# A change to a kernel

A Trainium2 kernel in raw Bass. Each change is traced through the code before it is run; then its result is given, and at the end why.

## The inputs

From the reference program:

~~~python
D_MODEL = 1024
BATCH = 1
SEQ = 1024
DEPTH = 1
GLA_HEADS = 4
GLA_V = D_MODEL // 2
GLA_DV = GLA_V // GLA_HEADS
GLA_DK = GLA_DV // 2
GLA_QK = GLA_HEADS * GLA_DK
GLA_GATE_RANK = 16
GLA_GATE_NORMALIZER = 16.0
HGRN_HEADS = 4
HGRN_V = D_MODEL - GLA_V
HGRN_DV = HGRN_V // HGRN_HEADS
HGRN_DK = 128
HGRN_K = HGRN_HEADS * HGRN_DK
MIX_WIDTH = GLA_V + HGRN_V
CHUNK = 64
D_FF = 4 * D_MODEL
N_MOD = 6
EPS = 1e-6
IN_SPLITS = (GLA_QK, GLA_QK, GLA_V, GLA_GATE_RANK, GLA_V,
             HGRN_K, HGRN_K, HGRN_V, HGRN_V)
IN_WIDTH = sum(IN_SPLITS)
IN_OFFSETS = [int(o) for o in np.cumsum(IN_SPLITS)[:-1]]
kernel_name = "hymba_style_gla_hgrn2_adaln_layer"
_drawn_inputs = setup_inputs
def setup_inputs(seed: int = 0) -> dict:
    key = jax.random.key(seed)
    ks = jax.random.split(key, 14)
    nrm = jax.random.normal
    f32 = jnp.float32
    return {
        "x": nrm(ks[0], (BATCH, SEQ, D_MODEL), f32),
        "c": nrm(ks[1], (BATCH, D_MODEL), f32),
        "w_ada": nrm(ks[2], (DEPTH, D_MODEL, N_MOD * D_MODEL), f32) * (D_MODEL ** -0.5),
        "b_ada": nrm(ks[3], (DEPTH, N_MOD * D_MODEL), f32) * 0.02,
        "w_in": nrm(ks[4], (DEPTH, D_MODEL, IN_WIDTH), f32) * (D_MODEL ** -0.5),
        "gla_gate_w2": nrm(ks[5], (DEPTH, GLA_GATE_RANK, GLA_QK), f32) * (GLA_GATE_RANK ** -0.5),
        "gla_gate_b2": nrm(ks[6], (DEPTH, GLA_QK), f32) * 0.02,
        "gla_norm_g": 1.0 + 0.02 * nrm(ks[7], (DEPTH, GLA_DV), f32),
        "hgrn_lb_logits": nrm(ks[8], (DEPTH + 1, HGRN_K), f32) * 0.1,
        "hgrn_norm_g": 1.0 + 0.02 * nrm(ks[9], (DEPTH, HGRN_DV), f32),
        "w_out": nrm(ks[10], (DEPTH, MIX_WIDTH, D_MODEL), f32) * (MIX_WIDTH ** -0.5),
        "w_mlp1": nrm(ks[11], (DEPTH, D_MODEL, D_FF), f32) * (D_MODEL ** -0.5),
        "w_mlp2": nrm(ks[12], (DEPTH, D_FF, D_MODEL), f32) * (D_FF ** -0.5),
        "final_norm_g": 1.0 + 0.02 * nrm(ks[13], (D_MODEL,), f32),
    }
def setup_inputs(seed=0):
    import zlib
    import numpy as np
    out = dict(_drawn_inputs(seed))
    spreads = {}
    factors = {'gla_gate_b2': 8.0,
     'gla_norm_g': 8.0,
     'hgrn_lb_logits': 8.0,
     'hgrn_norm_g': 8.0,
     'final_norm_g': 2.838}
    for name, (base, spread) in spreads.items():
        noise = np.random.default_rng([zlib.crc32(name.encode()), seed]).standard_normal(out[name].shape)
        drawn = base * np.exp(spread * noise) if base else spread * noise
        out[name] = __import__('jax').numpy.asarray(drawn.astype(out[name].dtype))
    for name, factor in factors.items():
        out[name] = (out[name] * factor).astype(out[name].dtype)
    return out
~~~

## The kernel

This version passes the check below. Parts that the changes do not touch are left out, as marked.

~~~python
from contextlib import ExitStack
import concourse.bass as bass
from concourse import mybir
F32 = mybir.dt.float32
F32R = mybir.dt.float32r
U8 = mybir.dt.uint8
U32 = mybir.dt.uint32
ACT = mybir.ActivationFunctionType
ALU = mybir.AluOpType
P = 128
D = 1024
T = 1024
KT = D // P
HALF = T // 2
# ... lines 15 to 17 left out
DFF = 4 * D
EPS = 1e-6
NORMALIZER = 16.0
GQ, GK, GV, GLR, GG, HQ, HF, HI, HG = 0, 256, 512, 1024, 1040, 1552, 2064, 2576, 3088
RANK = 16
U_OUT = 29
U_MLP = 37
OUT_HALVES = 2 * KT
KH = KT // 2
P1, P2, P3, P4, P5, P6, P7 = range(7)
# ... lines 28 to 31 left out
RING = 7
PLAIN = 16
PER_GROUP = 14
UP_GROUPS = DFF // 512
MLP_GROUPS = 2 * UP_GROUPS
LAST = MLP_GROUPS - 1
PRODUCTS = PLAIN + PER_GROUP * (MLP_GROUPS - 1)
BLOCK_ORDER = (3, 0, 1, 2)
def order_of(g):
    return LAST_ORDER if g == LAST else MID_ORDER
def product_at(n):
    if n < PLAIN:
        return 0, 7 + 4 * (n // 8) + n % 4, n // 4 % 2
    g, pos = divmod(n - PLAIN, PER_GROUP)
    return g + 1, order_of(g + 1)[pos // 2], pos % 2
# ... lines 47 to 49 left out
    half, r = divmod(prod - 7, 4)
    return half, r // 2, r % 2
def low_by_vector(n):
    g, prod, _ = product_at(n)
    return 1 <= g < UP_GROUPS and prod in (P5, P7, P6, P3)
LOW_NUMBER = [sum(low_by_vector(m) == low_by_vector(n) for m in range(n + 1)) for n in range(PRODUCTS)]
DOWN = number_of(UP_GROUPS, P1, 0)
def first_loaded(n):
# ... lines 58 to 67 stand in the diff
FIRST_LOW = [what for n in range(PRODUCTS) for what in first_low_at(n)]
def sum_number(g, kind, x):
    if g == LAST:
        at = {"S3": 2 * x, "S2": 2 * x + 1, "S1": 4 + x, "S4": 6 + x}[kind]
    else:
        at = {"S1": x, "S3": 2 + 2 * x, "S2": 3 + 2 * x, "S4": 6 + x}[kind]
    return 8 * (g - 1) + at + 1
def operand_number(fill, prod):
    return (P5, P7, P6, P4).index(prod) + 1 if fill == 0 else 4 + 7 * (fill - 1) + MID_ORDER.index(prod) + 1
def fills_after(n):
    g, prod, x = product_at(n)
    return x == 1 and g > UP_GROUPS and g % 2 == 1 and g < LAST
# ... lines 80 to 115 left out
def before(kind, gi):
    if kind == "v":
        return (0, 2, 6)[gi] if isinstance(gi, int) and gi < 3 else 10 + 2 * (gi - 3)
    if kind == "k":
        return 0 if isinstance(gi, int) and gi < 1 else 2 * (gi - 1)
    if kind == "z":
        return 2 * gi
    if kind == "ada":
        return (4, 8, 8)[gi] if isinstance(gi, int) and gi < 3 else 12
    if kind == "split":
        return (0, 0, 2)[gi] if isinstance(gi, int) and gi < 3 else 4 + 2 * (gi - 3)
    if kind == "up":
        return (0, 0, 8)[gi] if isinstance(gi, int) and gi < 3 else 16 + 4 * (gi - 3)
    if kind == "chunks":
        return (0, 0, 30)[gi] if isinstance(gi, int) and gi < 3 else 60 + 15 * (gi - 3)
    return (0, 0, 4)[gi] if isinstance(gi, int) and gi < 3 else 8 + 2 * (gi - 3)
# ... lines 132 to 144 left out
def hybrid_layer(nc, x, c, w_ada, b_ada, w_in, gate_w2, gate_b2, gla_g, lb_logits, hgrn_g, w_out, w1, w2,
                 final_g, out):
    steps = {name: attention_steps(*kinds) for name, kinds in GROUPS.items()}
    with ExitStack() as ctx:
        sem = lambda name: ctx.enter_context(nc.semaphore(name))
        bank = lambda name: ctx.enter_context(nc.psum_tensor(name, [P, HALF], F32))
        def at(name, kb, shape, dt=F32):
            return nc.alloc_sbuf_tensor_at(name, shape, dt, offset=int((17 + kb) * 1024))
        xT = at("xT", 0, [P, KT, T])
# ... lines 154 to 160 left out
        h_half = [at(f"h_half{i}", kb, [P, KT, HALF]) for i, kb in enumerate((128, 64))]
        quarter = [[at(f"quarter{x}{i}", 144 + 2 * (4 * x + i), [P, KH, P]) for i in range(4)] for x in range(2)]
        wr_hi = [at(f"wr_hi{i}", 160 + 4 * i + (0.5 if i == 6 else 0), [P, KH, P], F32R) for i in range(RING)]
        wr_lo = [at(f"wr_lo{i}", 162 + 4 * i + (0.5 if i == 6 else 0), [P, KH, P], F32R) for i in range(RING)]
        wr_full = [at(f"wr_full{i}", 162 + 4 * i + (0.5 if i == 6 else 0), [P, KH, P]) for i in range(RING)]
        hid = [{i: at(f"hid{x}{i}", 2 * (8 * x + n), [P, HALF]) for n, i in
# ... lines 167 to 190 left out
        raw = [at(f"raw{i}", 160 + 4 * i, [P, KT, P]) for i in range(2)]
        w_hi = [at(f"w_hi{i}", 168 + 4 * i, [P, KT, P], F32R) for i in range(2)]
        w_lo = [at(f"w_lo{i}", 176 + 4 * i, [P, KT, P], F32R) for i in range(2)]
        state = at("state", 184, [P, NC + 1, P])
        vT = [at(f"vT{i}", 184.5 + 4 * i, [P, T]) for i in range(2)]
        squares = at("squares", 184.5, [P, 4, HALF])
        k_nat = at("k_nat", 192.5, [P, 4, P])
        t0 = at("t0", 194.5, [P, T])
# ... lines 199 to 204 stand in the diff
        ones_r = at("ones", 202.5, [P, P], F32R)
        ones = ones_r[:, :].bitcast(F32)
        ident = at("ident", 203, [P, P])
        causal = at("causal", 203.5, [P, P])
        carry = at("carry", 204, [P, T], U8)
        w2s = at("w2s", 205, [RANK, 2 * P])
        mod = at("mod", 206, [P, 48])
# ... lines 212 to 220 left out
        SB = [bank(f"small_bank{i}") for i in range(4)]
# ... lines 222 to 228 left out
        squares2, sum2, rms_ready = sem("squares2"), sem("sum2"), sem("rms_ready")
# ... lines 230 to 233 left out
        whi_ready, wlo_ready, wlo_out = sem("whi_ready"), sem("wlo_ready"), sem("wlo_out")
        unit_filled = [sem(f"unit_filled{half}") for half in range(2)]
        unit_read = [sem(f"unit_read{half}") for half in range(2)]
        filled = {k: sem(f"{k}_filled") for k in ("rows", "x", "stat", "ada", "z", "v", "k", "sc", "up", "o", "ss", "y")}
# ... lines 238 to 250 left out
        h_scaled, h_high, h_low, t_full, gap_ready = (sem("h_scaled"), sem("h_high"), sem("h_low"), sem("t_full"),
# ... lines 252 to 254 left out
        quarter_loaded = [[sem(f"quarter_loaded{x}{i}") for i in range(4)] for x in range(2)]
        w_sum, wr_hi_ready, prod_done = sem("w_sum"), sem("wr_hi_ready"), sem("prod_done")
# ... lines 257 to 262 left out
        hid_ready = {i: sem(f"hid_ready{i}") for i in op_place}
# ... lines 264 to 267 left out
        def tok(t, half):
            return t[:, half * HALF:(half + 1) * HALF]
        def row(t, k):
            return t[:, k] if isinstance(k, int) else t[:, bass.ds(k, 1)].rearrange("p a b -> p (a b)")
        def col(t, j):
            return t[:, j:j + 1] if isinstance(j, int) else t[:, bass.ds(j, 1)]
# ... lines 274 to 279 left out
        def reads(prev, p, gi):
            if p[0] == "up":
                return before("chunks", gi) + chunks_after(prev, p[1])
            return before(p[0], gi) + p[4] + 1
        def tile_of(g, x, mi):
            return 4 * (g % 2) + 2 * x + mi
        def place_of(g, x):
            return (g // 2 if g < UP_GROUPS else BLOCK_ORDER[(g - UP_GROUPS) // 2]), 2 * (g % 2) + x
        MB = [[UB[2], UB[1], UB[0], UB[3]], [SB[0], SB[3], SB[1], SB[2]]]
# ... lines 289 to 291 left out
                half, mi, _ = plain_of(prod)
                return MB[x][PLAIN_BANK[mi, half]][:, :]
            return MB[x][BANK[prod]][:, :]
        def nth(g, x, prod=None):
# ... lines 296 to 301 stand in the diff
            return KH * (1 - n // 4 % 2) + 2 * (n // 8) + n // 2 % 2
        def h_place(half, k):
            return (((P1, P2), (P6, P3))[half][k // KH], k % KH)
        def groups(e, group):
            group("P0", 0, None)
            group("P1", 1, None)
# ... lines 308 to 316 left out
        def split_source(n):
            g, prod, x = product_at(n)
            if prod >= 7:
                return quarter[x][(prod - 7) % 4][:, :, :]
            i = {P1: 0, P2: 1, P4: 3, P6: 0}.get(prod)
            return (wr_full[n % RING] if i is None else quarter[x][i])[:, :, :]
# ... lines 323 to 327 left out
        def _(sp):
            def load_x(t):
                if t >= 4:
                    sp.wait_ge(filled["x"], 2 * (t - 3))
# ... lines 332 to 390 left out
            def load_quarter(g, pr, i):
# ... lines 392 to 407 left out
                else:
                    kb, m = place_of(g, pr)[0], tile_of(g, pr, mi)
                    src = w2[0, kb * D:(kb + 1) * D, m * P:(m + 1) * P].rearrange("(k two p) m -> two p k m", p=P, two=2)[kh]
                sp.dma_start(quarter[pr][i][:, :, :], src).then_inc(quarter_loaded[pr][i], 16)
            def store_hidden(g, pr, i):
                sp.wait_ge(hid_ready[i], nth(g, pr))
                kb, j = place_of(g, pr)
                sp.dma_start(hid_dram[kb, i, :, j, :], hid[pr][i][:, :]).then_inc(staged[i], 16)
            def load_operand(g, i):
                sp.wait_ge(prod_done, number_of(g, i, 1) + 1)
                kb = BLOCK_ORDER[(g + 1 - UP_GROUPS) // 2]
# ... lines 419 to 510 left out
        def _(pool):
# ... lines 512 to 569 left out
            def hidden_sums(n):
                g, prod, x = product_at(n)
                if g < UP_GROUPS and (prod == P3 or prod >= 7 and plain_of(prod) == (1, 1, 1)):
                    pool.wait_ge(hid_ready[P3], nth(g, x))
                    pool.wait_ge(b12_ready, nth(g, x))
                    if g:
                        pool.wait_ge(staged[P7], 32 * g)
                    else:
                        pool.wait_ge(x_spilled, 32)
                    pool.tensor_tensor(hid[x][P7][:, :], hid[x][P3][:, :], hid[x]["B12"][:, :], ALU.subtract
                                       ).then_inc(hid_ready[P7], 1)
                if g < UP_GROUPS and (prod == P4 or prod >= 7 and plain_of(prod) == (1, 1, 1)):
                    pool.wait_ge(hid_ready[P2], nth(g, x))
                    pool.wait_ge(hid_ready[P6], nth(g, x))
                    if g:
                        pool.wait_ge(staged[P4], 32 * g)
                    pool.tensor_tensor(hid[x][P4][:, :], hid[x][P2][:, :], hid[x][P6][:, :], ALU.subtract
                                       ).then_inc(hid_ready[P4], 1)
            for n in range(RING):
                low_weights(n)
            for n in range(PRODUCTS):
                if n + RING < PRODUCTS:
                    low_weights(n + RING)
                if n >= 1:
                    hidden_sums(n - 1)
        @block.scalar
        def _(act):
            def high(u, slot, loads):
                act.wait_ge(raw_loaded[slot], 16 * loads)
                if not isinstance(u, int) or u >= 2:
                    act.wait_ge(unit_filled[1], u - 1)
                act.activation(w_hi[slot][:, :, :], raw[slot][:, :, :], ACT.Copy).then_inc(whi_ready, 1)
            def high_of(u):
                high(u, u % 2, u // 2 + 1)
            def high_out(v):
# ... lines 605 to 614 stand in the diff
                act.activation(col(misc, j), one, func)
            def modulate(dst, k, half, shift, scale):
                act.activation(tok(dst[:, k], half), tok(dst[:, k], half), ACT.Identity, bias=col(mod, shift + k),
                               scale=col(mod, scale + k)).then_inc(modulated, 1)
# ... lines 619 to 627 left out
            act.activation(cond_t, cols[:, R_C:R_C + 8], ACT.Tanh, scale=0.5).then_inc(cond_ready, 1)
            act.wait_ge(setup, 3)
            act.activation(lb_e, lb_e, ACT.Exp).then_inc(lb_exp, 1)
# ... lines 631 to 635 left out
            act.activation(x_stat[:, :], x_stat[:, :], ACT.Sqrt, bias=eps, scale=1.0 / D).then_inc(x_rms, 1)
            high_of(0)
            for half in range(2):
                act.wait_ge(filled["stat"], half + 1)
                act.activation(tok(t0, half), SB[2 + half][:, :], ACT.Copy).then_inc(rms_ready, 1)
# ... lines 641 to 658 left out
            def group(name, gi, h):
# ... lines 660 to 679 left out
                def read_out(slot):
                    logs, splits = [], []
                    for p in s[slot]:
# ... lines 683 to 698 left out
                        elif kind == "o":
# ... lines 700 to 706 left out
                            act.activation(tok(row(mixed, head), half), src, ACT.Copy).then_inc(read["o"], 1)
# ... lines 708 to 715 left out
                    for which, n in splits:
                        act.wait_ge(o_squared, n + 1)
                        act.activation(sq_hi[:, which, :], stat[:, which, :], ACT.Copy).then_inc(sq_hi_ready, 1)
                    for which, n in logs:
                        act.wait_ge(read["ss"], n + 1)
                        act.activation(stat[:, which, :], stat[:, which, :], ACT.Exp, scale=-0.5).then_inc(o_rms, 1)
                if own == "G":
# ... lines 723 to 728 left out
                    for idx, (j, half) in enumerate(BY_HALVES):
                        if idx != 2:
                            read_out(4 + idx)
                        act.wait_ge(gated, 6 if idx < 2 else 5 + idx)
# ... lines 733 to 744 stand in the diff
                        if k >= 6:
                            act.wait_ge(gated, k + 3)
                        high_tile(mixed, a_hi, 1, k)
                    return
                sc = 1.0 / NORMALIZER if own == "P" else 1.0
                read_out(0)
                if own == "P":
# ... lines 752 to 756 left out
                    act.activation(t0[:, :], t0[:, :], ACT.Exp, scale=-1.0).then_inc(z_exp, 1)
                    act.wait_ge(z_exp, gi + 1)
                    act.activation(t0[:, :], t0[:, :], ACT.Ln, bias=one).then_inc(z_ln, 1)
                    read_out(1)
                else:
# ... lines 762 to 769 left out
                    act.activation(t0[:, :], t0[:, :], ACT.Ln).then_inc(log_a, 1)
# ... lines 771 to 775 left out
                act.activation(q_rel[:, :], t0[:, :], ACT.Exp, scale=sc).then_inc(e_q, 1)
                act.activation(k_rel[:, :], t0[:, :], ACT.Exp, scale=-sc).then_inc(e_k, 1)
                finished("k")
                act.wait_ge(d_last, gi + 1)
                act.activation(k_end[:, :], t0[:, :], ACT.Exp, scale=-sc).then_inc(e_end, 1)
# ... lines 781 to 787 left out
                act.activation(cum[:, :], cum[:, :], ACT.Exp, scale=sc).then_inc(e_cum, 1)
# ... lines 789 to 799 left out
                next_high(3)
            groups(act, group)
            def inverse_rms(half):
                act.wait_ge(filled["stat"], 2 + half + 1)
# ... lines 804 to 816 stand in the diff
                act.wait_ge(unit_read[half], out_done(v))
# ... lines 818 to 847 stand in the diff
            def high_first(i, part):
                if part is None:
                    act.wait_ge(op_loaded[i], 16)
                    act.activation(flat(op_hi[i][:, 0:2, :]), flat(op_full[i][:, 0:2, :]), ACT.Copy).then_inc(first_hi, 1)
                else:
                    act.wait_ge(hid_ready[i], nth(UP_GROUPS - 1, part))
                    act.wait_ge(prod_done, number_of(UP_GROUPS - 1, i, 1) + 1)
                    act.activation(op_hi[i][:, 2 + part, :], hid[part][i][:, :], ACT.Copy).then_inc(first_hi, 1)
# ... lines 856 to 865 left out
            def first_group(n):
# ... lines 867 to 870 left out
                act.wait_ge(prod_done, n + 1)
                act.wait_ge(x_spilled, 32)
                act.wait_ge(h_scaled, 2 * KT)
                act.activation(hid[x][kind][:, :], mlp_bank(x, prod), ACT.Relu).then_inc(bank_read[freed], 1)
                act.wait_ge(bank_read[freed], nth(0, x))
                act.activation(hid[x][kind][:, :], hid[x][kind][:, :], ACT.Square
                               ).then_inc(b12_ready if kind == "B12" else hid_ready[kind], 1)
            def up_product(n):
# ... lines 879 to 887 left out
                if prod == P2:
# ... lines 889 to 892 left out
                    act.wait_ge(bank_read[P2], nth(g, x))
                    act.activation(h[P1][:, :], h[P1][:, :], ACT.Square).then_inc(hid_ready[P1], 1)
            def hidden_of(n):
                g, prod, x = product_at(n)
                h = hid[x]
                if prod == P6:
                    act.wait_ge(bank_read[P6], nth(g, x))
# ... lines 900 to 903 left out
                if prod == P4:
                    act.wait_ge(bank_read[P4], nth(g, x))
                    relu_squared(h[P2][:, :], h[P2][:, :], hid_ready[P2])
            def first_operands(n):
# ... lines 908 to 910 left out
                if n == 7:
                    act.wait_ge(t_full, 1)
                    high_operand(P5)
# ... lines 914 to 916 left out
                if n == 15:
                    act.wait_ge(t_full, 3)
                    act.wait_ge(prod_done, 14 + 1)
                    high_operand(P6, h_half[0][:, 0:KH, :])
                if n == 18:
                    act.wait_ge(t_full, 4)
                    act.wait_ge(op_ready, operand_number(0, P6))
                    high_operand(P4)
# ... lines 925 to 940 stand in the diff
                        first_group(done)
                if 0 < g < UP_GROUPS:
# ... lines 943 to 948 stand in the diff
                    high_operand(prod)
            for t in range(TT + 1):
                if t < TT:
                    for j in range(2):
                        if t >= 2:
                            act.wait_ge(y_squared, 2 * t + j - 3)
                        act.wait_ge(filled["y"], 2 * t + j + 1)
                        act.activation(squares_end[:, 2 * (t % 2) + j, :], y_bank(t, j), ACT.Square, accum_out=fin[:, t, j:j + 1]
                                       ).then_inc(y_squared, 1)
                if t > 0:
                    act.wait_ge(y_sum, t)
                    act.activation(fin[:, t - 1, 3:4], fin[:, t - 1, 2:3], ACT.Sqrt, bias=eps, scale=1.0 / D
                                   ).then_inc(y_rms, 1)
        @block.tensor
        def _(pe):
            def product(out_ap, left, right, start=True, stop=True):
                return pe.matmul(out_ap, left, right, start=start, stop=stop)
            def half_unit(u, j, half, hi, lo, ready=None, tiles=range(KT)):
# ... lines 967 to 971 left out
                for k in tiles:
                    if ready:
                        ready(k, half)
                    wh, wl = w_hi[j % 2][:, k, :], w_lo[j % 2][:, k, :]
# ... lines 976 to 1099 left out
            def group(name, gi, h):
# ... lines 1101 to 1108 left out
                for jj in range(8):
# ... lines 1110 to 1116 left out
                    for p in steps[name][jj]:
# ... lines 1118 to 1120 left out
                        elif name == "P0":
                            kind, count = (("ada", 3), ("ada", 4), ("ada", 1), ("ada", 2))[b]
                            pe.wait_ge(read[kind], count)
                        else:
                            for kind in sorted(before_bank[b]):
                                pe.wait_ge(read[kind], before("chunks" if kind == "up" else kind, gi))
                        used[b] = p
                        if p[0] not in ("sc", "up", "o"):
                            step(prev, p, gi, u0)
                            continue
                        both.append(p)
                        if len(both) == (2 if prev == "P" or p[0] == "up" else 1):
                            {"sc": scores, "up": updates, "o": outputs}[p[0]](prev, both, gi)
                            both = []
# ... lines 1135 to 1141 stand in the diff
                    pe.wait_ge(unit_read[(v - 4) // KT], out_done(v - 4))
                else:
                    pe.wait_ge(unit_read[v // 2], U_OUT - 1 + v % 2)
                ready = split_ready(1) if m == 0 else None
# ... lines 1146 to 1152 stand in the diff
                    mm = product(dst, wl, ah, False, k == KT - 1)
                mm.then_inc(unit_filled[half], 1)
            for v in range(OUT_HALVES):
                out_unit(v)
                if v == KT:
                    pe.wait_ge(read["o"], before("o", 7))
                    pe.wait_ge(read["ss"], before("ss", 7))
                    pe.wait_ge(sum2, KT + 1)
                    token_sums(0)
            def last_sums():
                pe.wait_ge(sum2, OUT_HALVES)
                product(SB[3][:, :], ones[:, :], tok(t1, 1), True, False)
                pe.wait_ge(squares2, OUT_HALVES)
                product(SB[3][:, :], ones[:, :], squares[:, (OUT_HALVES - 1) % 4, :], False, True).then_inc(filled["stat"], 1)
            def mlp_product(n, tiles=range(KH)):
                g, prod, x = product_at(n)
                slot = n % RING
                dst = mlp_bank(x, prod)
                half, mi, kh = plain_of(prod) if prod >= 7 else (0, 0, 0)
                if tiles[0] == 0:
                    wait_low(pe, n)
                    if prod >= 7:
                        if n in (0, 2):
# ... lines 1176 to 1183 stand in the diff
                        pe.wait_ge(bank_read[P5], nth(g, x, P5))
                    elif prod == P4:
                        pe.wait_ge(bank_read[P7], nth(g, x, P7))
                    else:
                        pe.wait_ge(bank_read[{P1: P2, P5: P3, P7: P4, P6: P6}[prod]], nth(g - 1, x))
                    if x == 0 and g == 1 and prod in (P5, P7, P6, P4):
                        pe.wait_ge(op_ready, operand_number(0, prod))
                    if x == 0 and g == UP_GROUPS:
                        pe.wait_ge(first_lo, max(FIRST_LOW.index((prod, part)) + 1 for part in (None, 0, 1)))
                    elif x == 0 and g > UP_GROUPS and g % 2 == 0:
                        pe.wait_ge(op_ready, operand_number((g - UP_GROUPS) // 2, prod))
                source = prod if prod < 7 else h_place(half, KH * kh)[0]
                for k in tiles:
                    if prod >= 7 and x == 0 and mi == 0:
                        pe.wait_ge(h_low, KT * half + KH * kh + k + 1)
                    wh, wl = wr_hi[slot][:, k, :], wr_lo[slot][:, k, :]
# ... lines 1200 to 1204 left out
                if tiles[-1] == KH - 1:
                    mm.then_inc(prod_done, 1)
# ... lines 1207 to 1231 left out
        def _(dve):
# ... lines 1233 to 1305 left out
            dve.wait_ge(rms_ready, 2)
            dve.wait_ge(read["ada"], 4)
            for half in range(2):
                for k in range(4, KT + 2):
                    if k < KT:
                        dve.wait_ge(normalised, k + 1)
                        dve.tensor_scalar(tok(a_full[:, k], half), tok(a_full[:, k], half), col(mod, 8 + k), col(mod, k),
                                          ALU.mult, ALU.add).then_inc(modulated_late, 1)
                    if k in (7, 9):
                        split_low(8 + 4 * half + k - 5, a_full, a_hi, a_lo, half, k - 2)
# ... lines 1316 to 1321 stand in the diff
                def finished(kind):
                    total = sum(p[0] == kind for x in s for p in x)
                    if total:
                        dve.wait_ge(filled[kind], before(kind, gi) + total)
                def read_out(slot):
                    for p in s[slot]:
# ... lines 1328 to 1330 left out
                        if kind == "o":
                            at_n = split_number(prev, which, half)
                            if at_n is not None:
                                dve.wait_ge(sq_hi_ready, before("split", gi) + at_n + 1)
                                dve.tensor_tensor(sq_lo[:, which, :], stat[:, which, :],
                                                  sq_hi[:, which, :].bitcast(F32), ALU.subtract).then_inc(sq_lo_ready, 1)
                        if kind not in ("up", "sc", "ss", "z"):
# ... lines 1338 to 1343 left out
                        elif kind == "sc":
                            dve.wait_ge(filled["sc"], n + 1)
# ... lines 1346 to 1385 left out
                def gate(u, n, head, half=None, place=None):
# ... lines 1387 to 1391 left out
                    dve.wait_ge(normed, before("ss", gi) + (half + 1 if half is not None and head == 7 else 0))
                    dst = row(mixed, head) if half is None else tok(row(mixed, head), half)
# ... lines 1394 to 1400 left out
                if own == "G":
                    for j in range(2):
                        read_out(2 * j)
                        read_out(2 * j + 1)
                        gate(u0 + j, 4 + j, 4 + j)
# ... lines 1406 to 1419 stand in the diff
                    dve.wait_ge(z_ln, gi + 1)
                    dve.wait_ge(read["z"], 2 * gi + 2)
                    dve.scalar_tensor_tensor(t0[:, :], t0[:, :], -1.0, cum[:, :], ALU.mult, ALU.add
                                             ).then_inc(log_a, 1)
                else:
                    both_read(u0)
                    hh = h if h is not None else 0
                    dve.tensor_scalar(t0[:, :], t0[:, :], col(f_scale, hh), col(f_bias, hh), ALU.mult, ALU.add
                                      ).then_inc(forget_ready, 1)
                    dve.wait_ge(forget_ready, hh + 1)
                    dve.tensor_scalar(t1[:, :], t0[:, :], -1.0, 1.0, ALU.mult, ALU.add).then_inc(hk_ready, 1)
                read_out(1)
                dve.wait_ge(log_a, gi + 1)
                dve.tensor_tensor_scan(cum[:, :], carry[:, :], t0[:, :], 0.0, ALU.mult, ALU.add).then_inc(cum_ready, 1)
                dve.wait_ge(cum_ready, gi + 1)
                dve.tensor_tensor(chunked(t0), chunked(cum), at_chunk(CH // 2 - 1), ALU.subtract).then_inc(d_mid, 1)
# ... lines 1436 to 1438 left out
                dve.tensor_tensor(chunked(t0), chunked(cum), at_chunk(CH - 1), ALU.subtract).then_inc(d_last, 1)
# ... lines 1440 to 1448 left out
                if own == "H":
                    dve.scalar_tensor_tensor(t0[:, :], t0[:, :], 1.0, t1[:, :], ALU.add, ALU.mult).then_inc(q_silu, 1)
# ... lines 1451 to 1453 left out
                dve.scalar_tensor_tensor(q_rel[:, :], t0[:, :], factor, q_rel[:, :], ALU.mult, ALU.mult
# ... lines 1455 to 1457 left out
                if prev:
                    dve.wait_ge(read["up"], before("chunks", gi) + (30 if prev == "P" else 15))
# ... lines 1460 to 1463 left out
                dve.scalar_tensor_tensor(q_cum[:, :], t0[:, :], factor, cum[:, :], ALU.mult, ALU.mult
                                         ).then_inc(q_cum_ready, 1)
                read_out(7)
                if name == "P0":
                    dve.memset(masked[:, :, :], 0.0).then_inc(mask_zero, 1)
                    dve.wait_ge(mask_zero, 1)
# ... lines 1470 to 1482 stand in the diff
                prod, j = h_place(half, k)
                dve.scalar_tensor_tensor(op_lo[prod][:, j, :], h_half[half][:, k, :], col(mod, 24 + k),
                                         op_hi[prod][:, j, :].bitcast(F32), ALU.add, ALU.subtract).then_inc(h_low, 1)
            dve.wait_ge(read["ada"], 12)
            dve.tensor_tensor(shift_gap[:, :], mod[:, 24 + KH:24 + KT], mod[:, 24:24 + KH], ALU.subtract).then_inc(gap_ready, 1)
            for v in range(OUT_HALVES):
                half, m = divmod(v, KT)
                dve.wait_ge(unit_filled[half], out_done(v))
# ... lines 1491 to 1497 stand in the diff
                    dve.wait_ge(unit_read[0], U_MLP)
                if 10 <= v < 14:
                    for k in range(2 * (v - 10), 2 * (v - 9)):
                        scale_half(0, k)
# ... lines 1502 to 1504 left out
            def weight_sum(n, prod, kind):
                g, _, x = product_at(n)
                q = quarter[x]
                dst = q[0] if kind == "S2" else wr_full[number_of(g, prod, x) % RING]
                if kind == "S2":
                    dve.wait_ge(w_sum, sum_number(g, "S3", x))
                    dve.wait_ge(quarter_loaded[x][3], 16 * (g + 1))
                    wait_low(dve, number_of(g, P1, x))
                    a, b, op = q[3], wr_full[number_of(g, P7, x) % RING], ALU.subtract
                else:
                    dve.wait_ge(prod_done, number_of(g, prod, x) - RING + 1)
                    if kind == "S1":
                        dve.wait_ge(quarter_loaded[x][2], 16 * (g + 1))
                        dve.wait_ge(quarter_loaded[x][3], 16 * (g + 1))
                        a, b, op = q[2], q[3], ALU.add
                    elif kind == "S3":
                        dve.wait_ge(quarter_loaded[x][0], 16 * (g + 1))
                        dve.wait_ge(quarter_loaded[x][2], 16 * (g + 1))
                        a, b, op = q[0], q[2], ALU.subtract
                    else:
                        dve.wait_ge(quarter_loaded[x][1], 16 * (g + 1))
                        dve.wait_ge(w_sum, sum_number(g, "S2", x))
                        a, b, op = q[1], q[0], ALU.subtract
                dve.tensor_tensor(dst[:, :, :], a[:, :, :], b[:, :, :], op).then_inc(w_sum, 1)
            def weight_sums(n):
                g, prod, x = product_at(n)
                if prod == P5:
                    weight_sum(n, P5, "S1")
                if prod == (P6 if g == LAST else P7):
                    weight_sum(n, P7, "S3")
                    weight_sum(n, P6, "S2")
                if prod == P3:
                    weight_sum(n, P3, "S4")
# ... lines 1538 to 1588 left out
            def up_product(n):
                g, prod, x = product_at(n)
                b, h = mlp_bank(x, prod), hid[x]
                if prod in (P5, P7, P6, P3, P4):
                    dve.wait_ge(prod_done, n + 1)
                if prod == P5:
                    dve.wait_ge(bank_read[P1], nth(g, x, P1))
                    dve.tensor_tensor(p57[x][:, :], b, p1_sb[x][:, :], ALU.add).then_inc(bank_read[P5], 1)
                if prod == P7:
                    dve.wait_ge(bank_read[P5], nth(g, x, P5))
                    dve.tensor_tensor(p57[x][:, :], b, p57[x][:, :], ALU.add).then_inc(bank_read[P7], 1)
                if prod == P6:
# ... lines 1601 to 1603 left out
                    dve.wait_ge(hid_ready[P7], nth(g - 1, x))
                    dve.tensor_tensor(h[P3][:, :], b, p57[x][:, :], ALU.add).then_inc(bank_read[P6], 1)
                if prod == P3:
                    dve.wait_ge(c22_ready, nth(g - 1, x))
                    dve.wait_ge(hid_ready[P7], nth(g - 1, x))
                    dve.tensor_tensor(h["B12"][:, :], b, u2[x][:, :], ALU.add).then_inc(bank_read[P3], 1)
                if prod == P4:
                    dve.wait_ge(staged[P2], 32 * g)
                    dve.wait_ge(hid_ready[P4], nth(g - 1, x))
                    dve.tensor_tensor(h[P2][:, :], b, u2[x][:, :], ALU.add).then_inc(bank_read[P4], 1)
            def hidden_sums(n):
                g, prod, x = product_at(n)
                if g < UP_GROUPS and (prod == P3 or prod >= 7 and plain_of(prod) == (1, 1, 1)):
                    h = hid[x]
                    dve.wait_ge(b12_ready, nth(g, x))
                    dve.wait_ge(hid_ready[P1], nth(g, x))
                    dve.wait_ge(hid_ready[P3], nth(g, x))
                    if g:
                        dve.wait_ge(staged[P5], 32 * g)
# ... lines 1623 to 1630 stand in the diff
                    dve.tensor_tensor(flat(op_lo[i][:, 0:2, :]), flat(op_full[i][:, 0:2, :]),
                                      flat(op_hi[i][:, 0:2, :]).bitcast(F32), ALU.subtract).then_inc(first_lo, 1)
                else:
                    dve.tensor_tensor(op_lo[i][:, 2 + part, :], hid[part][i][:, :], op_hi[i][:, 2 + part, :].bitcast(F32),
                                      ALU.subtract).then_inc(first_lo, 1)
# ... lines 1636 to 1638 left out
            def down_product(n):
                g, prod, x = product_at(n)
                q = place_of(g, x)[1]
                b, done = mlp_bank(x, prod), bank_read[prod]
                m = tile_of(g, x, 0 if prod in (P2, P3) else 1)
                half = 0 if prod in (P2, P4) else 1
                first, closes = g < UP_GROUPS + 2, g >= LAST - 1
                dve.wait_ge(prod_done, n + 1)
                def add_to(tile, half, src, sem_):
                    dst = tok(xT[:, tile], half)
                    dve.scalar_tensor_tensor(dst, src, col(mod, 40 + tile), dst, ALU.mult, ALU.add).then_inc(sem_, 1)
                if prod == P1:
                    if first:
                        dve.tensor_copy(acc[q][:, :], b).then_inc(done, 1)
                    else:
                        dve.wait_ge(bank_read[P6], nth(g - 2, x))
                        dve.tensor_tensor(acc[q][:, :], b, acc[q][:, :], ALU.add).then_inc(done, 1)
                elif prod == P6:
                    dve.wait_ge(bank_read[P1], nth(g, x, P1))
                    dve.tensor_tensor(acc[q][:, :], b, acc[q][:, :], ALU.add).then_inc(done, 1)
                elif first and prod != P7:
                    for i in op_place:
                        dve.wait_ge(hid_ready[i], nth(UP_GROUPS - 1, 1) if i in (P1, P3, P5, P7) or g > UP_GROUPS
                                    or prod in (P3, P4) else nth(UP_GROUPS - 1, 0))
                    dve.tensor_scalar(tok(xT[:, m], half), b, col(mod, 40 + m), None, ALU.mult).then_inc(done, 1)
                else:
# ... lines 1665 to 1670 left out
                    elif prod == P7 and g < LAST:
                        dve.wait_ge(bank_read[P5], nth(g, x, P5))
                    else:
                        dve.wait_ge(done, nth(g - 2, x, prod))
                    if g > UP_GROUPS + 2:
                        dve.wait_ge(x_added, 4 * min(g - UP_GROUPS - 2, 4))
# ... lines 1677 to 1683 left out
                if prod == P6 and closes:
                    dve.wait_ge(bank_read[P6], nth(g, x))
                    dve.wait_ge(bank_read[P3], nth(g - 2, x))
                    add_to(tile_of(g, x, 0), 1, acc[q][:, :], acc_added)
                    dve.wait_ge(bank_read[P4], nth(g - 2, x))
# ... lines 1689 to 1691 left out
            def add_x_again(n):
                t, at_ = divmod(n - number_of(UP_GROUPS + 2, P1, 0), PER_GROUP)
# ... lines 1694 to 1697 left out
                if at_ == 1:
                    for prod in (P2, P3, P4, P5, P7):
                        dve.wait_ge(bank_read[prod], nth(UP_GROUPS + 1 + t, 1, prod))
                dst = tok(xT[:, m], half)
                dve.wait_ge(x_again_loaded[i % 2], 16 * (i // 2 + 1))
# ... lines 1703 to 1709 stand in the diff
                elif g >= UP_GROUPS:
                    down_product(n)
# ... lines 1712 to 1720 stand in the diff
                    low_operand(prod, (g + 1 - UP_GROUPS) // 2)
            def last_norm(tiles):
                for t in tiles:
                    if t < TT:
# ... lines 1725 to 1761 left out
~~~

## The check

Each version is built for the chip and then run in the instruction-level simulator with its race detector on. The run must end, and the outputs must be finite and agree with the reference within bounds. A version can fail by a data race, a semaphore race, a deadlock, NaN or inf, wrong values, a read of memory that it has not written, or a refusal by the build. The simulator fills memory that was never written with NaN and refuses most reads of bytes that still belong to an earlier tile.

## Change 1, to the kernel above

~~~diff
--- before.py
+++ after.py
@@ -58,10 +58,10 @@
     g, prod, x = product_at(n)
     return [(prod, None)] if g == UP_GROUPS - 1 and x == 1 else []
 def first_high_at(n):
-    parts = {DOWN - 8: (P1,), DOWN - 1: (P5, P3), DOWN: (P2, P7), DOWN + 1: (P6,), DOWN + 2: (P4,)}.get(n, ())
+    parts = {DOWN - 8: (P1,), DOWN - 2: (P5,), DOWN - 1: (P3,), DOWN: (P2, P7), DOWN + 1: (P6,), DOWN + 2: (P4,)}.get(n, ())
     return [(i, part) for i in parts for part in range(2)] + (first_loaded(n - 3) if n > 3 else [])
 def first_low_at(n):
-    parts = {DOWN - 7: (P1,), DOWN - 1: (P5,), DOWN: (P3,), DOWN + 1: (P2, P7), DOWN + 2: (P6,),
+    parts = {DOWN - 7: (P1,), DOWN - 2: (P5,), DOWN: (P3,), DOWN + 1: (P2, P7), DOWN + 2: (P6,),
              DOWN + 3: (P4,)}.get(n, ())
     return [(i, part) for i in parts for part in range(2)] + (first_loaded(n - 4) if n > 4 else [])
 FIRST_HIGH = [what for n in range(PRODUCTS) for what in first_high_at(n)]
@@ -199,6 +199,8 @@
         t1 = at("t1", 198.5, [P, T])
         gain = at("gain", 196.5, [P, D])
         fin = at("fin", 200.5, [P, TT, 4])
+        first_w_hi = [at(f"first_w_hi{v}", kb, [P, KT, P], F32R) for v, kb in enumerate((128, 136))]
+        first_w_lo = [at(f"first_w_lo{v}", kb, [P, KT, P], F32R) for v, kb in enumerate((132, 188.5))]
         shift_gap = at("shift_gap", 206.6875, [P, KH])
         hid_dram = nc.dram_tensor("hidden_scratch", [4, 7, P, KH, HALF], F32, kind="Internal").ap()
         x_dram = nc.dram_tensor("x_scratch", [P, KT, T], F32, kind="Internal").ap()
@@ -296,6 +298,8 @@
             return 2 * (g - (prod in (P1, P5, P7))) + x + 1
         def out_done(v):
             return U_OUT + v % KT + 1
+        def out_weights(v):
+            return (first_w_hi[v], first_w_lo[v]) if v < 2 else (w_hi[(U_OUT + v) % 2], w_lo[(U_OUT + v) % 2])
         def wait_low(e, n):
             e.wait_ge(wr_lo_dve if low_by_vector(n) else wr_lo_pool, LOW_NUMBER[n])
         def x_tile(n):
@@ -605,10 +609,12 @@
                 slot = (U_OUT + v) % 2
                 act.wait_ge(raw_loaded[slot], 16 * ((U_OUT + v) // 2 + 1))
                 if v < 2:
-                    act.wait_ge(unit_filled[1], U_OUT + v - 1)
+                    act.wait_ge(filled["sc" if v else "k"], before("sc" if v else "k", 7))
+                elif v < 4:
+                    act.wait_ge(unit_filled[1], U_OUT + v - 3)
                 else:
                     act.wait_ge(unit_filled[(v - 2) // KT], out_done(v - 2))
-                act.activation(w_hi[slot][:, :, :], raw[slot][:, :, :], ACT.Copy).then_inc(whi_ready, 1)
+                act.activation(out_weights(v)[0][:, :, :], raw[slot][:, :, :], ACT.Copy).then_inc(whi_ready, 1)
             def high_tile(full, hi, half, k):
                 act.activation(tok(hi[:, k], half), tok(full[:, k], half), ACT.Copy).then_inc(split_hi, 1)
             def ahead(j, func):
@@ -733,12 +739,15 @@
                         src = unit(2 + j, half)
                         act.activation(tok(t0, idx % 2), src, ACT.Tanh, scale=0.5)
                         act.activation(tok(t1, idx % 2), src, ACT.Copy).then_inc(unit_read[half], 1)
+                        if idx == 0:
+                            high_out(0)
+                            high_out(1)
                         if idx == 1:
                             for k in range(KT):
                                 act.wait_ge(gated, 6 if k < 6 else k + 1)
                                 high_tile(mixed, a_hi, 0, k)
                         if half == 1:
-                            high_out(j)
+                            high_out(2 + j)
                         if idx == 2:
                             read_out(4 + idx)
                     for k in range(KT):
@@ -804,13 +813,29 @@
                 act.activation(tok(t0, half), SB[2 + half][:, :], ACT.Ln, bias=eps, scale=1.0 / D
                                ).then_inc(read["stat"], 1)
                 act.wait_ge(read["stat"], half + 1)
-                act.activation(tok(t0, half), tok(t0, half), ACT.Exp, scale=-0.5).then_inc(rms_ready, 1)
+                act.activation(SB[2 + half][:, :], tok(t0, half), ACT.Exp, scale=-0.5).then_inc(rms_ready, 1)
             def high_half(half, k):
                 act.wait_ge(h_scaled, KT * half + k + 1)
                 prod, j = h_place(half, k)
                 act.activation(op_hi[prod][:, j, :], h_half[half][:, k, :], ACT.Identity, bias=col(mod, 24 + k)
                                ).then_inc(h_high, 1)
-            ahead(45, ACT.Ln)
+            def high_weights(n):
+                g, prod, x = product_at(n)
+                slot = n % RING
+                if n >= RING:
+                    act.wait_ge(prod_done, n - RING + 1)
+                elif n < 2:
+                    act.wait_ge(wlo_out, OUT_HALVES)
+                else:
+                    act.wait_ge(unit_filled[1], U_MLP)
+                    if n == 6:
+                        act.wait_ge(sum2, OUT_HALVES - 1)
+                if prod >= 7 or prod in (P1, P2, P4):
+                    act.wait_ge(quarter_loaded[x][(prod - 7) % 4 if prod >= 7 else {P1: 0, P2: 1, P4: 3}[prod]], 16 * (g + 1))
+                else:
+                    act.wait_ge(w_sum, sum_number(g, {P5: "S1", P7: "S2", P6: "S2", P3: "S4"}[prod], x))
+                act.activation(wr_hi[slot][:, :, :], split_source(n), ACT.Copy).then_inc(wr_hi_ready, 1)
+            act.preload_act_table_set("natural_log_exp_and_others")
             act.wait_ge(read["ada"], 12)
             for v in range(OUT_HALVES):
                 half, m = divmod(v, KT)
@@ -818,30 +843,16 @@
                 if v >= 4:
                     act.wait_ge(sum2, v - 2)
                 act.activation(squares[:, v % 4, :], tok(xT[:, m], half), ACT.Square).then_inc(squares2, 1)
-                if v + 2 < OUT_HALVES:
+                if 2 <= v < OUT_HALVES - 2:
                     high_out(v + 2)
                 if v == 9:
                     inverse_rms(0)
                 if 10 <= v < 14:
                     for k in range(2 * (v - 10), 2 * (v - 9)):
                         high_half(0, k)
-            ahead(46, ACT.Ln)
-            def high_weights(n):
-                g, prod, x = product_at(n)
-                slot = n % RING
-                if n >= RING:
-                    act.wait_ge(prod_done, n - RING + 1)
-                elif n < 2:
-                    act.wait_ge(wlo_out, OUT_HALVES)
-                else:
-                    act.wait_ge(unit_filled[1], U_MLP)
-                    if n == 6:
-                        act.wait_ge(sum2, OUT_HALVES - 1)
-                if prod >= 7 or prod in (P1, P2, P4):
-                    act.wait_ge(quarter_loaded[x][(prod - 7) % 4 if prod >= 7 else {P1: 0, P2: 1, P4: 3}[prod]], 16 * (g + 1))
-                else:
-                    act.wait_ge(w_sum, sum_number(g, {P5: "S1", P7: "S2", P6: "S2", P3: "S4"}[prod], x))
-                act.activation(wr_hi[slot][:, :, :], split_source(n), ACT.Copy).then_inc(wr_hi_ready, 1)
+                if v == 13:
+                    for n in range(2):
+                        high_weights(n)
             def high_operand(i, src=None):
                 act.activation(flat(op_hi[i][:, :, :]), flat(op_full[i][:, :, :] if src is None else src), ACT.Copy
                                ).then_inc(op_hi_ready, 1)
@@ -925,16 +936,14 @@
             def first_down(n):
                 for i, part in first_high_at(n):
                     high_first(i, part)
-            for n in range(2):
+            for n in range(2, RING):
                 high_weights(n)
             inverse_rms(1)
-            for n in range(2, RING):
-                high_weights(n)
             for n in range(PRODUCTS):
                 g, prod, x = product_at(n)
                 if 0 < g < UP_GROUPS:
                     up_product(n)
-                if n + RING < PRODUCTS:
+                if n + RING < PRODUCTS and n != DOWN - 1:
                     high_weights(n + RING)
                 if g == 0:
                     for done in {6: (1, 3), 7: (5, 7), 9: (9,), 11: (11,), 13: (13,), 15: (15,)}.get(n, ()):
@@ -943,6 +952,8 @@
                     hidden_of(n)
                 first_operands(n)
                 first_down(n)
+                if n == DOWN - 1:
+                    high_weights(n + RING)
                 if n >= 5 and fills_after(n - 5):
                     g, prod, x = product_at(n - 5)
                     act.wait_ge(op_loaded[prod], 16 * ((g + 1 - UP_GROUPS) // 2 + 1))
@@ -1135,7 +1146,6 @@
             groups(pe, group)
             def out_unit(v):
                 half, m = divmod(v, KT)
-                slot = (U_OUT + v) % 2
                 dst = OB[v % 4][:, :]
                 pe.wait_ge(wlo_out, v + 1)
                 if v >= 4:
@@ -1146,7 +1156,7 @@
                 for k in range(KT):
                     if ready:
                         ready(k, half)
-                    wh, wl = w_hi[slot][:, k, :], w_lo[slot][:, k, :]
+                    wh, wl = out_weights(v)[0][:, k, :], out_weights(v)[1][:, k, :]
                     ah, al = tok(a_hi[:, k], half), tok(a_lo[:, k], half)
                     product(dst, wh, ah, k == 0, False)
                     product(dst, wh, al, False, False)
@@ -1176,8 +1186,8 @@
                             pe.wait_ge(unit_read[1], out_done(12 + n))
                         if n == 8:
                             pe.wait_ge(unit_read[1], U_MLP)
-                        if n == 14:
-                            pe.wait_ge(rms_ready, 4)
+                        if n in (6, 14):
+                            pe.wait_ge(h_scaled, KT * (1 + n // 8))
                     elif prod == P2:
                         pe.wait_ge(bank_read[P1], nth(g, x, P1))
                     elif prod == P3:
@@ -1316,6 +1326,15 @@
             for n in range(16, 20):
                 add_ada(n)
             next_ada = [20]
+            def low_out(v):
+                hi, lo = out_weights(v)
+                dve.wait_ge(whi_ready, U_OUT + v + 1)
+                if v < 2:
+                    dve.wait_ge(filled["v" if v else "sc"], before("v", 6) if v else before("sc", 7))
+                elif v < 4:
+                    dve.wait_ge(unit_filled[1], U_OUT + v - 3)
+                dve.tensor_tensor(lo[:, :, :], raw[(U_OUT + v) % 2][:, :, :], hi[:, :, :].bitcast(F32), ALU.subtract
+                                  ).then_inc(wlo_out, 1)
             def group(name, gi, h):
                 own, prev = GROUPS[name]
                 s = steps[name]
@@ -1406,14 +1425,14 @@
                     for idx, (j, half) in enumerate(BY_HALVES):
                         if idx == 2:
                             low_mixed(0)
+                            low_out(2)
                         read_out(4 + idx)
                         gate(u0 + 2 + j, 6 + idx, 6 + j, half, idx % 2)
+                        if idx == 0:
+                            low_out(0)
+                            low_out(1)
+                    low_out(3)
                     low_mixed(1)
-                    for v in range(2):
-                        slot = (U_OUT + v) % 2
-                        dve.wait_ge(whi_ready, U_OUT + v + 1)
-                        dve.tensor_tensor(w_lo[slot][:, :, :], raw[slot][:, :, :], w_hi[slot][:, :, :].bitcast(F32),
-                                          ALU.subtract).then_inc(wlo_out, 1)
                     return
                 read_out(0)
                 if own == "P":
@@ -1470,13 +1489,8 @@
                 if own == "H":
                     gate(u0 + 3, hh, hh)
             groups(dve, group)
-            def low_out(v):
-                slot = (U_OUT + v) % 2
-                dve.wait_ge(whi_ready, U_OUT + v + 1)
-                dve.tensor_tensor(w_lo[slot][:, :, :], raw[slot][:, :, :], w_hi[slot][:, :, :].bitcast(F32), ALU.subtract
-                                  ).then_inc(wlo_out, 1)
             def scale_half(half, k):
-                dve.scalar_tensor_tensor(h_half[half][:, k, :], tok(xT[:, k], half), col(mod, 32 + k), tok(t0, half),
+                dve.scalar_tensor_tensor(h_half[half][:, k, :], tok(xT[:, k], half), col(mod, 32 + k), SB[2 + half][:, :],
                                          ALU.mult, ALU.mult).then_inc(h_scaled, 1)
             def low_half(half, k):
                 dve.wait_ge(h_high, KT * half + k + 1)
@@ -1491,7 +1505,7 @@
                 dst = tok(xT[:, m], half)
                 dve.scalar_tensor_tensor(dst, OB[v % 4][:, :], col(mod, 16 + m), dst, ALU.mult, ALU.add
                                          ).then_inc(unit_read[half], 1)
-                if v + 2 < OUT_HALVES:
+                if 2 <= v < OUT_HALVES - 2:
                     low_out(v + 2)
                 if v == 10:
                     dve.wait_ge(rms_ready, 3)
@@ -1623,8 +1637,12 @@
                         dve.wait_ge(staged[P6], 32 * g)
                         dve.wait_ge(hid_ready[P4], nth(g - 1, x))
                     dve.tensor_tensor(h[P5][:, :], h["B12"][:, :], h[P1][:, :], ALU.subtract).then_inc(hid_ready[P5], 1)
-                    dve.wait_ge(hid_ready[P5], nth(g, x))
-                    dve.tensor_tensor(h[P6][:, :], h[P3][:, :], h[P5][:, :], ALU.subtract).then_inc(hid_ready[P6], 1)
+                    if g < UP_GROUPS - 1:
+                        second_sum(g, x)
+            def second_sum(g, x):
+                h = hid[x]
+                dve.wait_ge(hid_ready[P5], nth(g, x))
+                dve.tensor_tensor(h[P6][:, :], h[P3][:, :], h[P5][:, :], ALU.subtract).then_inc(hid_ready[P6], 1)
             def low_first(i, part):
                 dve.wait_ge(first_hi, FIRST_HIGH.index((i, part)) + 1)
                 if part is None:
@@ -1703,7 +1721,7 @@
                 dve.tensor_tensor(dst, dst, x_again[i % 2][:, :], ALU.add).then_inc(x_added, 1)
             def mlp_step(n):
                 g, prod, x = product_at(n)
-                if n + RING < PRODUCTS:
+                if n + RING < PRODUCTS and n != DOWN - 1:
                     weight_sums(n + RING)
                 if 0 < g < UP_GROUPS:
                     up_product(n)
@@ -1712,9 +1730,16 @@
                 if n + RING - 1 < PRODUCTS:
                     low_weights(n + RING - 1)
                 first_operands(n)
-                if n >= 2:
+                if n >= 2 and n != DOWN - 1:
                     hidden_sums(n - 2)
+                if n == DOWN - 2:
+                    hidden_sums(n - 1)
+                if n == DOWN - 1:
+                    for x in range(2):
+                        second_sum(g, x)
                 first_down(n)
+                if n == DOWN - 1:
+                    weight_sums(n + RING)
                 add_x_again(n)
                 if n >= 6 and fills_after(n - 6):
                     g, prod, x = product_at(n - 6)
~~~

### Trace

1. The diff, hunk by hunk.
 - `first_high_at`/`first_low_at`: P5 moves to DOWN-2.
 - New tiles: `first_w_hi` at 128 and 136, `first_w_lo` at 132 and 188.5, 4 KiB each.
 - `out_weights(v)` selects those tiles for v<2.
 - `high_out`: new waits and destination. In G, `high_out(0)`, `(1)` run at idx 0 and `high_out(2+j)` at half 1.
 - `inverse_rms` writes SB[2+half]. `high_weights` moves up, with n=0,1 at v==13. One `preload_act_table_set` replaces two `ahead` calls.
 - Scalar loop: `high_weights(DOWN+6)` goes after `first_down`.
 - PE: `out_weights`, and h_scaled waits at n=6 and n=14.
 - DVE: `low_out` moves, `scale_half` reads SB, `hidden_sums` is split by `second_sum`, and `weight_sums(DOWN+6)` is delayed.

2. Operand counts. P5 at DOWN-2 appears in both the high and low dictionaries. `FIRST_HIGH` and `FIRST_LOW` are rebuilt from the same functions that issue the work, so `FIRST_HIGH.index((i, part)) + 1` matches issue order. PE takes `max(FIRST_LOW.index(...))` over None, 0 and 1, so it tracks the move too.

3. Space. [P,8,128] fp32 is 4 KiB. The ranges are 128-132, 132-136, 136-140 and 188.5-192.5. They lie in `h_half0` (128-144), and in `vT[1]` or `squares[2:4]` (188.5-192.5). Who still reads the earlier contents?
 - `before("v",6)` = 10+2*3 = 16. Four GLA and four HGRN heads at two fills give 16, so this is every v transpose, and `vT[1]` is free.
 - `before("k",7)` = 12 and `before("sc",7)` = 16. `before("o",7)` is used by PE as the total after all groups, so G is group 6 and these are also totals.
 - The names at 128-140 are in left-out lines, so their match to k and sc cannot be read. The waits cover all k transposes and all score matmuls. Nothing printed contradicts them.

4. Later users of the same bytes. `squares[:,2]` is written at v=2 after `unit_read[0]` of unit 2. That follows PE's unit 2 completion, and PE matmuls complete in order, so unit 1 has finished with `first_w_lo[1]`. `h_half[0]` is written from v=10, later still. Both close.

5. Normal slots. v=2: slot (29+2)%2=1, previously unit 27; the wait is `unit_filled[1]` >= 28, which is unit 27's count. v=3: slot 0, unit 28, wait 29. v=4: `out_done(2)`, same slot as v=2. v=15: `out_done(13)`. The loops issue `high_out`/`low_out` for v+2 with v=2..13, giving 4..15; G issues 0..3. Every v occurs once in order, so `whi_ready` U_OUT+v+1 and `wlo_out` v+1 hold.

6. Can G hang? Scalar at idx 0 finishes t0/t1 and `unit_read` before `high_out(0)`, so DVE's gate at idx 0 does not need the new work. DVE then runs `low_out(0)`, `low_out(1)`. Scalar at idx 1 issues its t0/t1 activations before waiting for `gated` 8, which DVE supplies at idx 1. At idx 2 Scalar waits `gated` 7, already given; it runs `high_out(2)`, which DVE's `low_out(2)` awaits. raw[1] for v=2 can be refilled after `low_out(0)`. `low_out(3)` follows the last gate, and Scalar issues `high_out(3)` at idx 3. The slots of the sc steps and the raw loads on SP are left out; no printed cycle exists.

7. v==13. `high_weights(0)` waits `wlo_out` 16. Scalar has issued `high_out(15)` just before, and `high_half` for k=6,7 as well. DVE at v=13 issues `low_out(15)` and meets no wait on `high_weights`. If the quarter loads need PE to finish units 14 and 15, PE needs only `wlo_out` 15, 16 and `unit_read` of units 10, 11, already available. wr_hi[0] and wr_hi[1] lie in raw[0] and raw[1], whose last reads are covered by `wlo_out` 16.

8. `inverse_rms` to PSUM. Ln reads SB[2+half] and writes t0. After `read["stat"]`, Exp writes fp32 to SB[2+half], legal for ScalarE. DVE reads it as its only PSUM input beside SBUF xT, also legal by the Trainium skill's PSUM page. DVE waits `rms_ready` 3 at v=10; the wait for half 1 is left out, but its producer count is unchanged.

9. When may PE overwrite those banks? n=6 is x=1, mi=1, half 0; n=14 is x=1, mi=1, half 1. The old wait on `rms_ready` 4 sat at n=14, consistent with SB3 there, and the new waits are `h_scaled` 8 and 16. The bank table is left out. For n=6, SB2 is also covered: PE passed `h_low` for half 0 at x=0, which needs `h_high` and so `h_scaled` 8. The PSUM page's bank-collision rule is thus respected.

10. Is half 1 circular? `inverse_rms(1)` now follows `high_weights(2..6)`. These need quarter loads, `unit_filled[1]` 37 and at n=6 `sum2` 15. None needs `rms_ready` 4. wr_hi[6] at 184.5-186.5 lies in `squares[0]`, whose v=12 use is consumed by `sum2` 15.

11. End of the up groups, UP_GROUPS=8. `up_product` order and the P3 and P4 conditions place P3 at DOWN-4, DOWN-3 and P4 at DOWN-2, DOWN-1 (`MID_ORDER` itself is left out). At DOWN-2 DVE runs `hidden_sums(DOWN-4)` and `(DOWN-3)`, making both P5 halves. Needed `b12_ready` for x=1 comes from Scalar's `hidden_of(n)` at DOWN-3, printed as `hidden_of(n)`. Scalar's `high_first(P5, 1)` then receives its value, and DVE's `low_first` follows.

12. DOWN-1. DVE skips the repeat of `hidden_sums(DOWN-3)`, makes both P6 halves after `hid_ready[P5]`, then `weight_sums(DOWN+6)`. Scalar's `high_weights(DOWN+6)` waits for that sum after the P3 copies. Pool waits for those weights before `hidden_sums(DOWN-2)`, which makes P4. Does anything ahead of them need that P4? DVE's `up_product` needs `hid_ready[P4]` only of g=6, and Scalar's P3 copies need none. At DOWN-2 Scalar issues `high_weights(DOWN+5)` before blocking on P5, so Pool passes. The chain closes. The reused name `x` in `for x in range(2)` is not consumed by later calls, which take n.

13. Remaining points. The table preload is a builder call whose definition is not printed; it names a real set with exp and ln from the Trainium skill's ScalarE page. Numerically the same values are formed.

14. Forecast: the waits and counts cover every printed access. The riskiest new access is the write to 128-140 during G, closed by `act.wait_ge(filled["sc" if v else "k"], ...)` and DVE's `filled["sc"]` wait as far as the printed lines show. A pass is expected, with leftover risk in the unseen layout.

Verdict before the run: it passes the check (chance of passing: 77 in 100).

### Result

The version failed with a data race.

~~~text
RaceCondition: Single-core race (core 0)
WRITE(first_w_lo1_178) without proper synchronization with prior op READ(state_166) which is PE instruction #1941, but this WRITE is only synchronized with PE instructions through #1911.
Prior Instruction I-5475 :  PE Matmult out=[dt.float32@small_bank2_set+64:[[512, 128], [1, 64]]] in=[dt.float32@q_cum_150_set+576:[[1024, 128], [1, 64]], dt.float32@state_166_set+1152:[[2176, 128], [1, 128]]] start_tensor_calc=False stop_tensor_calc=False tile_size=(128, 128) tile_position=(0, 0) 
Current Instruction I-10071 : DVE TensorTensor wait:S[v_filled]>=16 out=[dt.float32r@first_w_lo1_178_set:[[1024, 128], [1, 1024]]] in=[dt.float32@raw0_160_set:[[1024, 128], [1, 1024]], dt.float32@first_w_hi1_176_set:[[1024, 128], [1, 1024]]] op=AluOpType.subtract  update:S[wlo_out]++1
~~~

## Trying a fix

The message sets DVE's write of `first_w_lo[1]`, waiting for `v_filled` 16, against PE #1941, an output product reading `state` from element 1152; the write is ordered only behind #1911. `state` starts at 184 KiB and its row is 2176 fp32, 8.5 KiB, so element 1152 is at 188.5, where the new tile begins. Step 3 named `vT[1]` and `squares` but missed `state`. The v transposes end before G; G still owes two outputs, `before("o", 6)` = 14 against `before("o", 7)` = 16. The change's `filled["v"]` wait is the fault. A repair can wait for o 16. At idx 0 that could block on outputs likely in slot 5, so `low_out(1)` moves to idx 2, still before `low_out(2)`. The k and sc waits show no such slip in printed lines.

~~~diff
--- before.py
+++ after.py
@@ -1331,5 +1331,5 @@
                 dve.wait_ge(whi_ready, U_OUT + v + 1)
                 if v < 2:
-                    dve.wait_ge(filled["v" if v else "sc"], before("v", 6) if v else before("sc", 7))
+                    dve.wait_ge(filled["o" if v else "sc"], before("o" if v else "sc", 7))
                 elif v < 4:
                     dve.wait_ge(unit_filled[1], U_OUT + v - 3)
@@ -1426,4 +1426,5 @@
                         if idx == 2:
                             low_mixed(0)
+                            low_out(1)
                             low_out(2)
                         read_out(4 + idx)
@@ -1431,5 +1432,4 @@
                         if idx == 0:
                             low_out(0)
-                            low_out(1)
                     low_out(3)
                     low_mixed(1)
~~~

At o 16 every output product has finished reading `state`, and the earlier v transposes are covered by PE order. `wlo_out` still counts v = 0, 1, 2, 3. Scalar's `high_out(2)` needs only the raw slot that `low_out(0)` frees, and `high_out(3)` comes after idx 2, so no printed cycle appears. The risks are the hidden slots of the o steps and raw loads, and a second fault in the change's later hunks, which this run never reached. Chance of passing: 77 in 100.

The patched version passed the check.

The run confirms that the wait for o 16 and the move of `low_out(1)` to idx 2 together remove the race and do not deadlock; it was not run on a chip. It is a cure; idx 0's early `low_out(1)` is given up. Slot 5 was a guess at left-out lines; no run tested the wait or the move alone. The forecast's "needs only the raw slot" is false: `high_out(2)` also waits for `unit_filled[1]` 28.

## Why change 1 failed

The rule is in the message, and the Trainium skill's architecture page agrees: engines run in parallel and are ordered only by semaphores. Before the change these two remainders went to `w_lo`, at 176 to 184, which ends where `state` begins, so no such order was needed. A chip could be harmed, since the matmul would take weight remainders as recurrent state whenever the DVE write came first.

The trace in hindsight. Step 3 went wrong. It named only "`vT[1]` or `squares[2:4]`" as the owners of 188.5 to 192.5, and it concluded with "every v transpose, and `vT[1]` is free". The count of 16 was right, but `state`, printed one line above `vT`, was never given an extent. A wait on v transposes does not cover output matmuls that PE issues after them; the G group still has such steps, as the branch `if kind == "o":` and the two fills between `before("o", 6)` and `before("o", 7)` show.

Step 4 looked at later users of the same bytes, so it could not catch this. Step 14 then claimed that "the waits and counts cover every printed access", which is false for the write over `state`. It named the 128 to 140 writes as the riskiest access and left out the 188.5 tile. The patched version keeps the k and sc waits on the other three tiles and passes.

To carry over. When a new tile is laid over fixed SBUF offsets, compute the byte range of every allocation that could reach it, including large ones that start lower, and check that the waits before the new write order it after the last access to each. A wait that frees one alias need not free another over the same bytes.
